# A change to a kernel

A Trainium2 kernel in Tile for eight cores. Each change is traced through the code before it is run; then its result is given, and at the end why.

## The inputs

From the reference program:

~~~python
D_MODEL = 1024
BATCH = 1
SEQ = 1024
DEPTH = 2
D_MIX = 1024
W_GRP = D_MIX // 4
HEAD_DIM = 64
N_HEADS = W_GRP // HEAD_DIM
NSA_DK = 64
CMP_STRIDE = 16
CMP_BLOCK = 2 * CMP_STRIDE
CMP_HIDDEN = 128
SEL_BLOCK = 64
N_SEL = 16
WINDOW = 512
Q_BLOCK = 128
REL_BUCKETS = 32
REL_MAX_EXACT = REL_BUCKETS // 2
REL_MAX_DIST = 128
SGU_CHUNK = 128
CONV_WIDTH = 31
RWKV_LORA = 32
RWKV_GN_EPS = 64e-5
RWKV_SHIFT_W = 3 * W_GRP + 2 * RWKV_LORA
PLE_DIM = 256
NORM_EPS = 1e-6
NEG = -1e30
FORCE = 1e4
PROJ_WIDTHS = [
    W_GRP, NSA_DK, NSA_DK, NSA_DK, NSA_DK, NSA_DK, NSA_DK, 3 * N_HEADS, W_GRP,
    W_GRP, W_GRP, W_GRP,
    W_GRP, W_GRP, W_GRP,
    RWKV_SHIFT_W, W_GRP,
]
N_IN = sum(PROJ_WIDTHS)
kernel_name = "hybrid_nsa_gmlp_conformer_rwkv7_block"
_drawn_inputs = setup_float32
def setup_float32(seed: int = 0) -> dict:
    key = jax.random.key(0)
    ks = iter(jax.random.split(key, 40))
    nrm = lambda shape, s=1.0: s * jax.random.normal(next(ks), shape, jnp.float32)
    D, L, C, H = DEPTH, RWKV_LORA, W_GRP, N_HEADS
    return {
        "x": nrm((BATCH, SEQ, D_MODEL)),
        "p": nrm((DEPTH, BATCH, SEQ, PLE_DIM)),
        "rel_bias": nrm((REL_BUCKETS, N_HEADS), 0.5),
        "w_in": nrm((D, D_MODEL, N_IN), D_MODEL ** -0.5),
        "w_out": nrm((D, D_MIX, D_MODEL), D_MIX ** -0.5),
        "g_pre": 1.0 + nrm((D, D_MODEL), 0.05),
        "g_post": 1.0 + nrm((D, D_MODEL), 0.05),
        "nsa_pos": nrm((D, 2, CMP_BLOCK, NSA_DK), 0.1),
        "nsa_w1": nrm((D, 2, CMP_BLOCK * NSA_DK, CMP_HIDDEN), (CMP_BLOCK * NSA_DK) ** -0.5),
        "nsa_w2": nrm((D, 2, CMP_HIDDEN, NSA_DK), CMP_HIDDEN ** -0.5),
        "sgu_ln_g": 1.0 + nrm((D, C), 0.05),
        "sgu_ln_b": nrm((D, C), 0.02),
        "sgu_w": nrm((D, H, SGU_CHUNK, SGU_CHUNK), SGU_CHUNK ** -0.5),
        "sgu_b": 1.0 + nrm((D, H, SGU_CHUNK), 0.05),
        "conv_w": nrm((D, CONV_WIDTH, C), CONV_WIDTH ** -0.5),
        "conv_b": nrm((D, C), 0.02),
        "conv_ln_g": 1.0 + nrm((D, C), 0.05),
        "conv_ln_b": nrm((D, C), 0.02),
        "conv_pw": nrm((D, C, C), C ** -0.5),
        "conv_pw_b": nrm((D, C), 0.02),
        "rwkv_mu": jax.random.uniform(next(ks), (D, RWKV_SHIFT_W), jnp.float32),
        "rwkv_w0": -2.0 + nrm((D, C), 1.0),
        "rwkv_w_up": nrm((D, L, C), 0.5 * L ** -0.5),
        "rwkv_a0": nrm((D, C), 0.1),
        "rwkv_a_up": nrm((D, L, C), 0.5 * L ** -0.5),
        "rwkv_k_k": 0.85 + nrm((D, C), 0.05),
        "rwkv_k_a": 1.0 + nrm((D, C), 0.05),
        "rwkv_r_k": nrm((D, H, HEAD_DIM), 0.1),
        "rwkv_gn_g": 1.0 + nrm((D, C), 0.05),
        "rwkv_gn_b": nrm((D, C), 0.02),
        "ple_proj": nrm((D, PLE_DIM, D_MODEL), PLE_DIM ** -0.5),
        "ple_gate": nrm((D, D_MODEL, D_MODEL), D_MODEL ** -0.5),
    }
def setup_float32(seed=0):
    import zlib
    import numpy as np
    out = dict(_drawn_inputs(seed))
    spreads = {}
    factors = {'nsa_pos': 3.336,
     'sgu_ln_g': 3.616,
     'sgu_ln_b': 8.0,
     'conv_b': 3.284,
     'conv_ln_b': 6.59,
     'conv_pw_b': 4.051,
     'rwkv_k_k': 3.085,
     'rwkv_gn_b': 4.047}
    for name, (base, spread) in spreads.items():
        noise = np.random.default_rng([zlib.crc32(name.encode()), seed]).standard_normal(out[name].shape)
        drawn = base * np.exp(spread * noise) if base else spread * noise
        out[name] = __import__('jax').numpy.asarray(drawn.astype(out[name].dtype))
    for name, factor in factors.items():
        out[name] = (out[name] * factor).astype(out[name].dtype)
    return out
def setup_inputs():
    return {k: jnp.asarray(v).astype(jnp.bfloat16) for k, v in setup_float32(0).items()}
~~~

## The kernel

This version passes the check below. Parts that the changes do not touch are left out, as marked.

~~~python
import math
import numpy as np
import ml_dtypes
import concourse.bass as bass
import concourse.tile as tile
from concourse import mybir
from concourse.kernels.custom_comms.mesh import tile_mesh_allgather_device
F32 = mybir.dt.float32
BF = mybir.dt.bfloat16
ACT = mybir.ActivationFunctionType
ALU = mybir.AluOpType
AX = mybir.AxisListType
GROUPS = [list(range(8))]
NEG = -1e30
NC = 8
SHIFT = 1040
VL = 2176
E05 = math.exp(-0.5)
GC = math.sqrt(2.0 / math.pi)
def input_shard_spec():
    a = ("core_a", "core_b", "hbm")
    return {"x": (None, a, None), "p": (None, None, a, None)}
def _bucket(n):
    n = np.maximum(n, 0)
    nf = np.maximum(n, 16).astype(np.float32)
    large = 16 + (np.log(nf / np.float32(16)) / np.float32(math.log(8.0)) * np.float32(16)).astype(np.int32)
    large = np.minimum(large, 31)
    return np.where(n < 16, n, large)
def _consts():
    i = np.arange(128)
    s, t = i[:, None], i[None, :]
    ident = (s == t).astype(np.float32)
    anti = (s + t == 127).astype(np.float32)
    m_lt = (s < t).astype(np.float32)
    m_le = (s <= t).astype(np.float32)
    levels = []
    for b in (1, 2, 4, 8, 16, 32, 64):
        levels.append(((s // (2 * b) == t // (2 * b)) & (s % (2 * b) >= b) & (t % (2 * b) < b)).astype(np.float32))
    e = np.arange(VL)
    d = e - SHIFT
    oh = np.zeros((33, VL), np.float32)
    oh[32] = d < 0
    oh[_bucket(d), e] += d >= 0
    wmask = (s >= t).astype(np.float32) * NEG
    shm = (s == t - 1).astype(np.float32) - ident
    mid = (s <= 63).astype(np.float32) * np.ones((128, 128), np.float32)
    c_ex = m_lt - mid
    c_in = m_le - mid
    c_su = (s > t).astype(np.float32)
    w2 = np.stack([(i <= 63), np.ones(128)], 1).astype(np.float32)
    return ident, anti, m_lt, m_le, levels, oh, wmask, shm, c_ex, c_in, c_su, w2
def kernel(tc, ins, outs):
    nc = tc.nc
    bfnp = ml_dtypes.bfloat16
    ident_n, anti_n, m_lt_n, m_le_n, lev_n, oh_n, wmask_n, shm_n, c_ex_n, c_in_n, c_su_n, w2_n = _consts()
    out = outs[0]
    pid = nc.partition_id()
    cb = np.concatenate([m_lt_n, m_le_n, m_lt_n, m_le_n, lev_n[0].T] + lev_n + [wmask_n], 1)
    cba_d = nc.inline_tensor(np.concatenate([ident_n, anti_n, shm_n], 1).astype(bfnp), name="cba")
    cb_d = nc.inline_tensor(cb.astype(bfnp), name="cb")
    cf = np.concatenate([c_ex_n, c_in_n, c_su_n, w2_n], 1)
    cf_d = nc.inline_tensor(cf.astype(np.float32), name="cf")
    oh_d = nc.inline_tensor(oh_n.astype(bfnp), name="oh")
    aug_n = np.zeros((10, 8, 128), np.float32)
    for c in range(8):
        aug_n[c, :] = (7 - np.arange(8) > c)[:, None]
    aug_n[8, 0:6] = 1
    aug_n[9] = NEG
    aug_d = nc.inline_tensor(aug_n.reshape(10, 1024).astype(bfnp), name="aug")
    vec_d = nc.dram_tensor("vec_d", [4, VL], BF)
    from contextlib import ExitStack
    with ExitStack() as es:
        cp = es.enter_context(tc.tile_pool(name="cp", bufs=1))
        wp = es.enter_context(tc.tile_pool(name="wp", bufs=1))
        sp = es.enter_context(tc.tile_pool(name="sp", bufs=1))
        pr_ = es.enter_context(tc.tile_pool(name="pr", bufs=3, space=bass.MemoryType.PSUM))
        pa_ = es.enter_context(tc.tile_pool(name="pa", bufs=1, space=bass.MemoryType.PSUM))
        po = es.enter_context(tc.tile_pool(name="po", bufs=1, space=bass.MemoryType.PSUM))
        pb_ = es.enter_context(tc.tile_pool(name="pb", bufs=1, space=bass.MemoryType.PSUM))
        pw_ = es.enter_context(tc.tile_pool(name="pw", bufs=1, space=bass.MemoryType.PSUM))
        def mr_(shape=(128, 512), dt=F32, name="mr"):
            return alloc(pr_, shape, dt, "r", name, 3)
        aflip = [0]
        def mm(shape=(128, 512), dt=F32, name="mm"):
            aflip[0] ^= 1
            return (ma if aflip[0] else mc)(shape, dt, name)
        def ma(shape=(128, 512), dt=F32, name="mm"):
            return alloc(pa_, shape, dt, "a", name, 1)
        def mc(shape=(128, 512), dt=F32, name="mm"):
            return alloc(pa_, shape, dt, "c", name, 1)
        def mo(shape=(128, 512), dt=F32, name="mo"):
            return alloc(po, shape, dt, "po", name, 1)
        wb = [0]
        def mw(shape=(128, 512), dt=F32, name="mw"):
            wb[0] = 1
            return alloc(pw_, shape, dt, "w", name, 1)
        def mb(shape=(128, 512), dt=F32, name="mb"):
            return alloc(pb_, shape, dt, "b", name, 1)
        ALIAS = {"x1": "every2", "xin": "mix", "tz": "NMQ", "rk": "sq", "DT": "sq", "x1T": "hT", "ysq": "sq", "bon": "lw", "every0": "every2", "mT": "hd", "hal": "kk0", "tc_": "cvt0", "pph": "TT", "zs": "TT", "zm": "NMQ", "swT": "sw", "pT_": "ycT", "k1": "Kt"}
        def t_(shape, dt, name):
            return alloc(sp, shape, dt, ALIAS.get(name, name), name, 1)
        HOP = {"PE": 0.18, "DVE": 0.13, "ACT": 0.13, "POOL": 0.13, "SP": 1.0, "CC": 0.3}
        free = {"PE": 0.0, "DVE": 0.0, "ACT": 0.0, "POOL": 0.0, "SP": 0.0}
        wr, rd = {}, {}
        slots = {}
        dmaq = [0.0]
        outst = []
        lastpool = [None]
        def alloc(pool, shape, dt, tag, name, bufs):
            t = pool.tile(list(shape), dt, tag=tag, name=name) if bufs == 1 else pool.tile(list(shape), dt, tag=tag, bufs=bufs, name=name)
            key = t[:].name
            hist = slots.setdefault(tag, [])
            if len(hist) >= bufs:
                old = hist[-bufs]
                e = max(wr.get(old, (0.0, ""))[0], rd.get(old, 0.0)) + 0.15
                wr[key] = (e, "")
            hist.append(key)
            return t
        def is_ap(x):
            return hasattr(x, "space") and hasattr(x, "name") and hasattr(x, "free_size")
        class Op:
            def __init__(self, eng, name, fn, a, k, pin=True):
                self.t0 = None
                self.eng, self.opname, self.fn, self.a, self.k, self.pin = eng, name, fn, a, k, pin
                aps = [x for x in list(a) + [v for n, v in k.items() if n not in ("accum_out", "out")] if is_ap(x)]
                outs_ = [k[n] for n in ("out", "accum_out") if n in k and is_ap(k[n])]
                if "out" not in k and aps:
                    outs_.append(aps[0])
                    aps = aps[1:]
                self.w, self.r = outs_, aps
                self.wn = [x.name for x in outs_]
                self.rn = [x.name for x in aps]
                self.dur = self.cost()
            def as_(self, t, suffix):
                self.wn = [n + suffix if n == t[:].name else n for n in self.wn]
                return self
            def cost(self):
                if self.eng == "SP":
                    return 0.38
                o = self.w[0] if self.w else None
                e = o.free_size() if o is not None else 0
                if self.eng == "PE":
                    c = e * 0.00052
                    if self.r and self.r[0].dtype == F32:
                        c *= 4
                    return max(c, 0.03)
                ps = any(x.space == bass.MemoryType.PSUM for x in self.w + self.r)
                f4 = ps or any(x.dtype == F32 and x.free_size() > 8 for x in self.w + self.r)
                n_in = max([e] + [x.free_size() for x in self.r])
                if self.eng == "DVE":
                    if self.opname in ("tensor_reduce", "bn_stats", "scalar_tensor_tensor"):
                        return 0.07 + n_in * 0.00105
                    return 0.07 + n_in * (0.00105 if f4 else 0.00052)
                if self.eng == "ACT":
                    return 0.05 + n_in * 0.00085
                if ALU.pow in self.a:
                    return 0.55 if e < 4 else 1.0
                return 0.05 + n_in * (0.0023 if self.opname != "memset" else 0.0005)
            def ready(self):
                t = 0.0
                for n in self.rn:
                    if n in wr:
                        e, g = wr[n]
                        t = max(t, e + (0.0 if g == self.eng else HOP.get(g, 0.0)))
                for n in self.wn:
                    if n in wr:
                        e, g = wr[n]
                        if g != "SP" or self.eng != "SP":
                            t = max(t, e if g == self.eng else e + (0.1 if g else 0.0))
                    if n in rd:
                        t = max(t, rd[n] + 0.1 if self.eng != "PE" else rd[n])
                return t
            def start(self):
                return max(free[self.eng], self.ready())
            def commit(self, s):
                e = s + self.dur
                free[self.eng] = e
                for n in self.rn:
                    rd[n] = max(rd.get(n, 0.0), e)
                if self.eng == "SP":
                    o = self.a[0] if self.a else self.k["out"]
                    src = self.a[1] if len(self.a) > 1 else self.k["in_"]
                    nb = 2.0
                    for d in o.shape:
                        nb *= d
                    inner = src.shape[-1] * 2
                    dur = max(nb / 330e3 * (2.0 if inner <= 256 else 1.0), 0.05)
                    b = max(dmaq[0], s + 1.2)
                    dmaq[0] = b + dur; print("MDL", self.wn, round(s,2), round(b,2), round(b+dur,2))
                    outst.append(b + dur)
                    if len(outst) >= 8:
                        free["SP"] = max(free["SP"], outst[-8])
                    for n in self.wn:
                        wr[n] = (b + dur, "SP")
                    for n in self.rn:
                        rd[n] = max(rd.get(n, 0.0), b + dur)
                    return
                for n in self.wn:
                    wr[n] = (max(e, wr.get(n, (0, ""))[0]), self.eng)
            def emit(self):
                r = self.fn(*self.a, **self.k)
                if self.pin:
                    tc.keep_in_program_order(r)
                if self.eng == "POOL":
                    lastpool[0] = r.ins
        class Gather(Op):
            def __init__(self, out_, in_, stream=None):
                self.t0 = None
                self.eng, self.o, self.i, self.stream = "POOL", out_, in_, stream
                self.wn, self.rn = [out_.name], [in_.name]
                self.dur = 0.1
            def commit(self, s):
                free["POOL"] = s + 0.1
                rd[self.i.name] = max(rd.get(self.i.name, 0.0), s + 1.0)
                nb = 2.0
                for d in self.o.shape:
                    nb *= d
                b = max(dmaq[0], s + 0.6)
                dmaq[0] = b + nb / 360e3
                wr[self.o.name] = (dmaq[0] + 1.3, "CC")
            def emit(self):
                with tc.issue_after(lastpool[0]):
                    tile_mesh_allgather_device(tc, self.o, self.i, "R p f -> S p R f", replica_groups=GROUPS, stream=self.stream)
        def gather(o, i, stream=None):
            return Gather(o, i, stream)
        class need:
            def __init__(self, L, f):
                self.L, self.f = L, f
        class Pin:
            def __init__(self, eng, name):
                self._e, self._n = eng, name
            def __getattr__(self, n):
                f = getattr(self._e, n)
                return lambda *a, **k: Op(self._n, n, f, a, k)
        V, S, G, T, Q = Pin(nc.vector, "DVE"), Pin(nc.scalar, "ACT"), Pin(nc.gpsimd, "POOL"), Pin(nc.tensor, "PE"), Pin(nc.sync, "SP")
        dma = Q.dma_start
        def rsqrt(out_, in_, n):
            yield G.tensor_tensor(out_, in_, mhalf[:, 0:n], ALU.pow)
        x_sb = sp.tile([128, 1024], F32, name="x_sb")
        xin = t_([128, 1024], BF, "xin")
        CB = cp.tile([128, cb.shape[1]], BF, name="CB")
        CBa = cp.tile([128, 384], BF, name="CBa")
        smalls = [cp.tile([74, 128], BF, name=f"small{i}") for i in range(2)]
        IDb = CBa[:, 0:128]
        ANTI = CBa[:, 128:256]
        M_LT, M_LE = CB[:, 0:128], CB[:, 128:256]
        LEV = [CB[:, 640 + 128 * j: 768 + 128 * j] for j in range(7)]
        LEVT = [CB[:, 512:640]]
        rb = cp.tile([33, 4], BF, name="rb")
        ones = cp.tile([128, 128], BF, name="ones")
        mhalf = cp.tile([128, 8], F32, name="mhalf")
        every1 = cp.tile([128, 16, 514], BF, name="every1")
        Sall = cp.tile([128, 8, 2, 64], BF, name="Sall")
        cat = cp.tile([65, 128], BF, name="cat")
        pay = cp.tile([128, 514], BF, name="pay")
        pay2 = cp.tile([128, 384], BF, name="pay2")
        S0 = cp.tile([128, 2, 128], BF, name="S0")
        hid = cp.tile([128, 2, 64], BF, name="hid")
        vc = cp.tile([64, 65], BF, name="vc")
        kcT = cp.tile([97, 64], BF, name="kcT")
        qS = cp.tile([97, 4, 128], BF, name="qS")
        qW = cp.tile([97, 4, 128], BF, name="qW")
        wkS = cp.tile([97, 8, 128], BF, name="wkS")
        wkW = cp.tile([97, 5, 128], BF, name="wkW")
        zE = cp.tile([128, 7, 128], BF, name="zE")
        everyZ = cp.tile([128, 9, 7], BF, name="everyZ")
        zl = cp.tile([128, 7], BF, name="zl")
        halfid = cp.tile([128, 128], BF, name="halfid")
        SM = [cp.tile([128, 74], F32, name=f"sm{i}") for i in range(2)]
        SMB = [cp.tile([128, 74], BF, name=f"smb{i}") for i in range(2)]
        CF = cp.tile([128, cf.shape[1]], F32, name="CF")
        C_EX, C_IN, C_SU, W2 = CF[:, 0:128], CF[:, 128:256], CF[:, 256:384], CF[:, 384:386]
        WMK = CB[:, 1536:1664]
        SHM = CBa[:, 256:384]
        hkR = cp.tile([128, 4, 2, 128], BF, name="hkR")
        hkc_ = cp.tile([64, 4, 128], BF, name="hkc")
        oh_s = wp.tile([33, VL], BF, tag="Wg", name="oh_s")
        vec_s = wp.tile([4, VL], BF, tag="Wp", name="vec_s")
        ROWSA = [("rwkv_k_k", 256), ("rwkv_mu", 832), ("rwkv_k_a", 256)]
        ROWSB = [("rwkv_r_k", 256), ("rwkv_gn_g", 256), ("rwkv_gn_b", 256), ("sgu_ln_g", 256), ("sgu_ln_b", 256),
                 ("conv_ln_g", 256), ("conv_ln_b", 256), ("g_post", 1024)]
        PIECES = (("WR", 0, 2444, 3276), ("WA", 0, 0, 908), ("Wo", 512, 3276, 3532), ("Wo", 0, 1676, 2188),
# ... lines 283 to 285 left out
        LY = [Layer(), Layer()]
# ... lines 287 to 290 left out
        def walloc(L, i, t):
            w = {"WR": 832, "WA": 908, "Wo": 1024, "Wg": 1024}[t]
            if t == "WR":
                big = alloc(wp, [128, 6656], BF, "WR", f"WR{i}", 1)
                L.wt[t] = big[:, 0:8 * 832].rearrange("p (k c) -> p k c", k=8)
            else:
                L.wt[t] = alloc(wp, [128, 8, w], BF, t, f"{t}w{i}", 1)[:]
        def loadw(i, n, step=1):
            L = LY[i]
            t, o, a, b = PIECES[n]
            wsrc = ins["w_in"][i].rearrange("(k p) n -> p k n", p=128)
            for k0 in range(0, 8, step):
                yield dma(L.wt[t][:, k0:k0 + step, o:o + b - a], wsrc[:, k0:k0 + step, a:b])
        def loadrows(i, spec, tag):
            L = LY[i]
            tot = sum(w for _, w in spec)
            rows = alloc(wp, [128, tot], BF, tag, f"{tag}{i}", 1)
            c0 = 0
            for nm, w in spec:
                L.P[nm] = rows[:, c0:c0 + w]
                c0 += w
                a = ins[nm][i]
                src = a.rearrange("a b -> (a b)") if len(a.shape) == 2 else a
                yield dma(L.P[nm], src.unsqueeze(0).to_broadcast([128, src.shape[0]]))
        def load_lora(i):
            lo = alloc(wp, [65, 512], BF, "lora", f"lora{i}", 1)
            yield G.memset(lo[:], 0.0)
            yield dma(lo[0:32, 0:256], ins["rwkv_w_up"][i, :, :])
            yield dma(lo[32:64, 256:512], ins["rwkv_a_up"][i, :, :])
            yield dma(lo[64:65, 0:256], ins["rwkv_w0"][i, :].unsqueeze(0))
            yield dma(lo[64:65, 256:512], ins["rwkv_a0"][i, :].unsqueeze(0))
            LY[i].lo = lo
        def load_w1(i):
            L = LY[i]
            L.w1 = alloc(wp, [128, 32, 128], BF, "w1", f"w1_{i}", 1)
            for a in range(2):
                for q in range(0, 32, 8):
                    yield dma(L.w1[64 * a:64 * a + 64, q:q + 8, :], ins["nsa_w1"][i, a].rearrange("(q d) n -> d q n", d=64)[:, q:q + 8, :])
            L.w2t = cp.tile([128, 2, 64], BF, name=f"w2_{i}")
            yield dma(L.w2t[:], ins["nsa_w2"][i].rearrange("a p d -> p a d"))
            L.pos = t_([64, 64], BF, "pos")
            yield dma(L.pos[:], ins["nsa_pos"][i].rearrange("a q d -> (a q) d"))
        def load_misc(i):
            L = LY[i]
# ... lines 335 to 347 left out
        def load_out(i, which):
            L = LY[i]
            tag, nm = (("Wo", "w_out"), ("Wg", "ple_gate"))[which]
            t = alloc(wp, [128, 8, 1024], BF, tag, f"{nm}{i}", 1)
            for k in range(8):
                yield dma(t[:, k, :], ins[nm][i].rearrange("(k p) n -> p k n", p=128)[:, k, :])
            if which:
                L.Wgt = t
            else:
                L.Wout = t
        def Wc(L, k, c0, c1):
            for (t, o, a, b) in PIECES:
                if a <= c0 and c1 <= b:
                    return L.wt[t][:, k, c0 - a + o:c1 - a + o]
            raise ValueError(c0)
        def proj(L, c0, w, lhs, p_, col=0):
            for k in range(8):
                yield T.matmul(p_[:, col:col + w], lhs(k), Wc(L, k, c0, c0 + w), start=k == 0, stop=k == 7)
            return p_
        def mkgate(L, j, src):
            tt = t_([128, 256], F32, f"gtmp{int(j > 0)}")
            yield S.activation(tt[:], src, ACT.Tanh, scale=0.5)
            yield V.scalar_tensor_tensor(L.gate[:, j, :], tt[:], 1.0, src, ALU.add, ALU.mult)
        def Rgen(i):
            L = LY[i]
            P = L.P
# ... lines 374 to 413 left out
            L.done.add("ex0")
            own = lambda k: hT[:, k, 32:160]
            yield need(L, "ld_WR")
            yield need(L, "ld_rowsA")
# ... lines 418 to 446 left out
            L.done.add("hd")
            plor = mo((64, 128))
            lor = plor[:]
            yield T.matmul(lor, zm[:, 768:832], SHM, start=True, stop=False, skip_group_check=True)
# ... lines 451 to 465 left out
            yield V.tensor_tensor(kk0[:], xk[:, 0:256], P["rwkv_k_k"], ALU.mult)
            pl = mo()
            yield T.matmul(pl[:], cat[:, :], L.lo[:], start=True, stop=True)
            tz = t_([128, 512], F32, "tz")
# ... lines 470 to 483 left out
            yield from rsqrt(rn[:], nrm[:], 4)
            pe = mo()
            yield T.matmul(pe[:, 0:256], C_EX, lw[:], start=True, stop=True)
            yield T.matmul(pe[:, 256:512], C_IN, lw[:], start=True, stop=True)
# ... lines 488 to 514 left out
            TT = t_([128, 2, 4, 128], BF, "TT")
# ... lines 516 to 521 left out
            XX, LT = [], []
            pLs = []
            for s in range(2):
# ... lines 525 to 530 left out
                pLs.append(pL)
            m2 = lambda m: m.unsqueeze(1).to_broadcast([128, 2, 128])
            for s in range(2):
                pL = pLs[s]
# ... lines 535 to 546 left out
            NMQ = t_([128, 4, 3, 128], BF, "NMQ")
            MV = t_([128, 4, 64], BF, "MV")
# ... lines 549 to 552 left out
            DT = t_([128, 2, 128], F32, "DT")
            def nmq(hh):
                j, s = hh // 2, hh % 2
                sl = slice(64 * s, 64 * s + 64)
                p_ = mr_((128, 3, 128))
                yield T.matmul(p_[:, 0, :], TT[sl, j, 2, :], TT[sl, j, 1, :], start=True, stop=True)
                yield T.matmul(p_[:, 1:3, :], TT[sl, j, 3, :], TT[sl, j, 0:2, :], start=True, stop=True)
                yield V.tensor_tensor(NMQ[:, hh].rearrange("p a b -> p (a b)"), p_[:].rearrange("p a b -> p (a b)"), CB[:, 128:512], ALU.mult)
# ... lines 561 to 589 left out
            for lev in range(1, 7):
# ... lines 591 to 600 left out
                for s in range(2):
# ... lines 602 to 610 left out
                    nx = t_([128, 2, 2, 128], BF, f"XX{s}{lev % 2}")
                    f = lambda a: a[:, a0:2].rearrange("p a b c -> p (a b c)")
                    if s == 0:
                        yield V.tensor_tensor(f(nx), f(pxx), f(XX[s]), ALU.add)
# ... lines 615 to 618 left out
                L.done.add(f"X{lev}")
            XTh = lambda hh: XX[hh % 2][:, 1, hh // 2, :]
            pg = [mr_((128, 2, 2, 64)), mr_((128, 2, 2, 64))]
            GH = t_([128, 2, 2, 2, 64], BF, "GH")
            for s in range(2):
# ... lines 624 to 627 left out
                yield (V.tensor_copy if s == 0 else S.copy)(GH[:, s].rearrange("p a b c -> p (a b c)"), pg[s][:].rearrange("p a b c -> p (a b c)"))
            GHh = lambda hh, n: GH[:, hh % 2, hh // 2, n, :]
            L.done.add("GH")
            pa = mr_((128, 2, 2, 64))
# ... lines 632 to 737 left out
        def bonus(i):
            L = LY[i]
# ... lines 740 to 750 left out
            bon = L.bon
            yield G.tensor_tensor(bon[:].rearrange("p (h d) -> p h d", h=4), v_.rearrange("p (h d) -> p h d", h=4),
                            rks[:].unsqueeze(2).to_broadcast([128, 4, 64]), ALU.mult)
            yield G.tensor_tensor(bon[:], bon[:], P["rwkv_gn_b"], ALU.add)
            yield G.tensor_tensor(bon[:], bon[:], L.gate[:, 3, :], ALU.mult)
            L.gg = t_([128, 256], BF, "gg")
            yield G.tensor_tensor(L.gg[:], P["rwkv_gn_g"], L.gate[:, 3, :], ALU.mult)
            L.done.add("bon")
        def lnorm(L, dst, src, gk, bk, eps, nm):
            st = t_([128, 6], F32, nm + "st")
            yield V.bn_stats(st[:], src)
            ag = t_([128, 2], F32, nm + "ag")
            yield V.bn_aggr(ag[:], st[:])
            ve = t_([128, 1], F32, nm + "ve")
            yield V.tensor_scalar(ve[:], ag[:, 1:2], eps, None, ALU.add)
            rv = t_([128, 1], F32, nm + "rv")
            yield from rsqrt(rv[:], ve[:], 1)
            t0 = t_([128, 256], BF, nm + "t0")
            yield V.tensor_scalar(t0[:], src, ag[:, 0:1], rv[:], ALU.subtract, ALU.mult)
            yield V.tensor_tensor(t0[:], t0[:], L.P[gk], ALU.mult)
            yield V.tensor_tensor(dst, t0[:], L.P[bk], ALU.add)
        def F1gen(i):
            L = LY[i]
            P = L.P
            yield need(L, "hT")
            hT = L.hT
            own = lambda k: hT[:, k, 32:160]
            yield need(L, "ld_WA")
            WA = L.wt["WA"]
            pk = mm((128, 384))
            for (c0, w, col) in ((256, 128, 0), (384, 64, 128), (512, 64, 256)):
                for k in range(8):
                    yield T.matmul(pk[0:w, col:col + 128], WA[:, k, c0:c0 + w], own(k), start=k == 0, stop=k == 7)
            yield S.copy(pay[:, 0:128], pk[:, 0:128])
            yield S.copy(pay[0:64, 128:384], pk[0:64, 128:384])
            pv = yield from proj(L, 448, 460, own, mm())
            yield S.copy(pay[:, 384:448], pv[:, 0:64])
            yield S.copy(pay[:, 449:513], pv[:, 128:192])
            yield gather(every1[:, 7:15, :], pay[:], stream="kv")
            L.done.add("kv")
            thg = t_([128, 12], F32, "thg")
            yield S.activation(thg[:], pv[:, 192:204], ACT.Tanh, scale=0.5)
            gts = t_([128, 4, 3], F32, "gts")
            yield from mkgate(L, 0, pv[:, 204:460])
            yield V.tensor_scalar(gts[:].rearrange("p h b -> p (h b)"), thg[:], 1.0, 0.5, ALU.add, ALU.mult)
            pq = mm((64, 4, 128))
            for hh in range(4):
                for k in range(8):
                    yield T.matmul(pq[:, hh, :], WA[:, k, 64 * hh:64 * hh + 64], own(k), start=k == 0, stop=k == 7)
            yield S.mul(qS[0:64], pq[:], 0.125)
            yield V.tensor_copy(qW[0:64], qS[0:64])
            L.done.add("WAfree")
            L.gts = gts
            L.done.add("F1a")
        def attn_tools(L, mk, sfx):
            IDB4 = IDb.unsqueeze(1).to_broadcast([128, 4, 128])
            gts = L.gts
            def neg_rows(mx, q):
                nm = t_([128, 4], BF, "nm" + sfx)
                yield V.tensor_scalar(nm[:], mx, -1e29, -1.0, ALU.max, ALU.mult)
                pr = mk((97, 4, 128))
                for hh in range(4):
                    yield T.matmul(pr[96:97, hh, :], nm[:, hh:hh + 1], IDb, start=True, stop=True)
                yield S.copy(q[96:97].rearrange("p a b -> p (a b)"), pr[96:97].rearrange("p a b -> p (a b)"))
            def finish(po_, br, dst):
                den = t_([128, 4], F32, "den" + sfx)
                yield V.tensor_scalar(den[:], po_[:, :, 64], 1e-30, None, ALU.max)
                yield V.reciprocal(den[:], den[:])
                yield V.tensor_tensor(den[:], den[:], gts[:, :, br], ALU.mult)
                yield V.tensor_tensor(dst, po_[:, :, 0:64], den[:].unsqueeze(2).to_broadcast([128, 4, 64]), ALU.mult)
            def hk(hs, j):
                a = hkR[:, hs, j, :]
                return a.rearrange("p a b -> p (a b)") if hs.stop - hs.start == 1 else a
            def smax(q, kt, nch, spans, mx_):
                for (heads, half, m0, m1) in spans:
                    pm = mk((128, 4, 128))
                    if len(heads) == 1:
                        hh = heads[0]
                        near = [m for m in (nch - 2, nch - 1) if m0 <= m < m1]
                        yield T.matmul(pm[:, 0:m1 - m0], q[0:66, hh, :], kt[0:66, m0:m1, :], start=True, stop=not near)
                        for m in near:
                            yield T.matmul(pm[:, m - m0, :], hk(slice(hh, hh + 1), nch - 1 - m), ANTI, start=False, stop=m == near[-1])
                        yield V.tensor_reduce(mx_[:, hh, half:half + 1], pm[:, 0:m1 - m0].rearrange("p a b -> p (a b)"), AX.X, ALU.max)
                    else:
                        yield T.matmul(pm[:], IDb, WMK.unsqueeze(1).to_broadcast([128, 4, 128]), start=True, stop=False, skip_group_check=True)
                        for hh in heads:
                            yield T.matmul(pm[:, hh, :], q[0:66, hh, :], kt[0:66, m0, :], start=False, stop=hh == 3, skip_group_check=True)
                        yield V.tensor_reduce(mx_[:, :, half], pm[:], AX.X, ALU.max)
            def sexp(br, q, kt, vchunk, nch, pob, dst, mks):
                prev = None
                def pv_(pT, m):
                    for hh in range(4):
                        yield T.matmul(pob[:, hh, :], pT[:, hh, :], vchunk(m), start=(m == 0 and hh == 0),
                                 stop=(m == nch - 1 and hh == 3), skip_group_check=True)
                for m in range(nch):
                    pc = mks[m % len(mks)]((128, 4, 128))
                    j = nch - 1 - m
                    pre = j <= 1 or (nch == 5 and j == 4)
                    if j <= 1:
                        yield T.matmul(pc[:], ANTI, hk(slice(0, 4), j), start=True, stop=False)
                    elif pre:
                        yield T.matmul(pc[:], WMK, IDB4, start=True, stop=False)
                    yield T.matmul(pc[:], kt[:, m, :], q[:], start=not pre, stop=True)
                    pT = alloc(sp, [128, 4, 128], BF, "pT" + sfx, "pT" + sfx, 2)
                    yield S.activation(pT[:], pc[:], ACT.Exp)
                    if prev is not None:
                        yield from pv_(*prev)
                    prev = (pT, m)
                yield from pv_(*prev)
                yield from finish(pob, br, dst)
            return neg_rows, finish, smax, sexp
        def SELgen(i):
            L = LY[i]
            yield need(L, "F1a")
            neg_rows, finish, smax, sexp = attn_tools(L, ma, "s")
            yield V.tensor_copy(wkS[0:64], every1[0:64, bass.ds(pid, 8), 128:256])
            wvS = t_([128, 8, 65], BF, "wvS")
            yield G.tensor_copy(wvS[:], every1[:, bass.ds(pid, 8), 384:449])
            yield need(LY[0], "hk0")
            mx8 = t_([128, 4, 2], F32, "mx8")
            mx = t_([128, 4], F32, "mx")
            yield from smax(qS, wkS, 8, [((hh,), half, 4 * half, 4 * half + 4) for hh in range(4) for half in range(2)], mx8)
            yield V.tensor_reduce(mx[:], mx8[:], AX.X, ALU.max)
            yield from neg_rows(mx[:], qS)
            L.ys = t_([128, 4, 64], F32, "yt")
            yield from sexp(1, qS, wkS, lambda m: wvS[:, m, :], 8, mo((128, 4, 65)), L.ys[:], [ma, mw] if "F2b" in L.done else [ma])
            wb[0] = 0
            L.done.add("sel")
        def CWgen(i):
            L = LY[i]
            yield need(L, "F1a")
            neg_rows, finish, smax, sexp = attn_tools(L, mc, "c")
            yield need(L, "ld_w1")
            pos = L.pos
            pt = mc((128, 64), BF)
            yield T.transpose(pt[0:64, 0:64], pos[:, :], CBa[0:64, 0:64])
            yield S.copy(every1[0:64, 15, 0:32], pt[0:64, 0:32])
            pt2 = mc((128, 64))
            yield T.matmul(pt2[64:128, 0:32], pos[:, :], CBa[0:64, 32:64], start=True, stop=True)
            yield S.copy(every1[64:128, 15, 0:32], pt2[64:128, 0:32])
            hz = t_([128, 2, 64], F32, "hz")
            hth = t_([128, 2, 64], F32, "hth")
            posb = t_([128, 2], F32, "posb")
            w1, w2t = L.w1, L.w2t
            for a in range(2):
                sl = slice(64 * a, 64 * a + 64)
                ph = mc((128, 2, 72))
                kv = every1[sl, 7:16, 0:128].rearrange("p r (n q) -> p r n q", q=16)
                for part in range(2):
                    for q in range(16):
                        yield T.matmul(ph[:, part], w1[sl, 16 * part + q, :], kv[:, :, :, q], start=q == 0, stop=q == 15)
                yield V.tensor_copy(posb[:, a:a + 1], ph[:, 0, 64:65])
                yield V.tensor_tensor(posb[:, a:a + 1], posb[:, a:a + 1], ph[:, 1, 65:66], ALU.add)
                yield V.tensor_scalar(hz[:, a, 0:63], ph[:, 0, 0:63], posb[:, a:a + 1], None, ALU.add)
                yield V.tensor_tensor(hz[:, a, 0:63], hz[:, a, 0:63], ph[:, 1, 1:64], ALU.add)
                yield S.activation(hth[:, a, 0:63], hz[:, a, 0:63], ACT.Tanh, scale=0.5)
                yield V.scalar_tensor_tensor(hid[:, a, 0:63], hth[:, a, 0:63], 1.0, hz[:, a, 0:63], ALU.add, ALU.mult)
            yield S.copy(wkW[0:64], every1[0:64, 3:16][:, bass.ds(pid, 5), 256:384])
            wv = t_([128, 5, 65], BF, "wv")
            yield G.tensor_copy(wv[:], every1[:, 3:16][:, bass.ds(pid, 5), 449:514])
            pkc = mc((128, 128))
            yield T.matmul(pkc[0:64, 0:64], w2t[:, 0, :], hid[:, 0, :], start=True, stop=True)
            yield T.matmul(pkc[0:64, 64:128], hid[:, 1, :], w2t[:, 1, :], start=True, stop=True)
            yield S.mul(kcT[0:64, :], pkc[0:64, 0:64], 0.5)
            yield S.mul(vc[:, 0:64], pkc[0:64, 64:128], 0.5)
            L.done.add("hid")
            yield need(LY[0], "hk0")
            J64 = CBa[0:64, 192:256]
            hkc = hkc_
            pm = mc((128, 4, 64))
            for hh in range(4):
                yield T.matmul(pm[:, hh, :], qS[0:64, hh, :], kcT[0:64, :], start=True, stop=False)
                yield T.matmul(pm[:, hh, :], hkc[:, hh, :], J64, start=False, stop=True)
            mxc = t_([128, 4], F32, "mxc")
            yield V.tensor_reduce(mxc[:], pm[:], AX.X, ALU.max)
            yield from neg_rows(mxc[:], qW)
            pc = mc((128, 512))
            yield T.matmul(pc[0:64, :], J64, hkc[:].rearrange("p h t -> p (h t)"), start=True, stop=False)
            yield T.matmul(pc[0:64, :], kcT[:], qW[:].rearrange("p h t -> p (h t)"), start=False, stop=True)
            ptc = t_([64, 4, 128], BF, "ptc")
            yield S.activation(ptc[:].rearrange("p h t -> p (h t)"), pc[0:64, :], ACT.Exp)
            poc = mc((128, 4, 65))
            for hh in range(4):
                yield T.matmul(poc[:, hh, :], ptc[:, hh, :], vc[:], start=True, stop=True)
            ya = t_([128, 4, 64], F32, "ya")
            yw = t_([128, 4, 64], F32, "yw")
            yield from finish(poc, 0, ya[:])
            mxw = t_([128, 4, 2], F32, "mxw")
            mx = t_([128, 4], F32, "mxc")
            spw = [((hh,), 0, 1, 5) for hh in range(4)] + [((0, 1, 2, 3), 1, 0, 1)]
            yield from smax(qW, wkW, 5, spw, mxw)
            yield V.tensor_reduce(mx[:], mxw[:], AX.X, ALU.max)
            yield from neg_rows(mx[:], qW)
            yield need(L, "mix")
            yield from sexp(2, qW, wkW, lambda m: wv[:, m, :], 5, mc((128, 4, 65)), yw[:], [mr_])
            yield V.tensor_tensor(ya[:], ya[:], yw[:], ALU.add)
            yield need(L, "sel")
            yield V.tensor_tensor(ya[:], ya[:], L.ys[:], ALU.add)
            yield V.tensor_tensor(L.mix[:, 0:256], ya[:].rearrange("p h d -> p (h d)"), L.gate[:, 0, :], ALU.mult)
            L.done.add("F1")
        def F2gen(i):
            L = LY[i]
            P = L.P
            yield need(L, "hT")
            hT = L.hT
            own = lambda k: hT[:, k, 32:160]
            yield need(L, "ld_Wo")
            pzd = yield from proj(L, 3276, 256, own, mb())
            yield from mkgate(L, 3, pzd[:, 0:256])
            L.done.add("zd")
            yield need(L, "halo")
            xc = t_([128, 2, 160], BF, "xc")
            for c in range(2):
                gl = mb((128, 2, 160))
                for n in range(2):
                    c0 = 1676 + 256 * n + 128 * c
                    for k in range(8):
                        yield T.matmul(gl[:, n, :], Wc(L, k, c0, c0 + 128), hT[:, k, :], start=k == 0, stop=k == 7)
                tt = t_([128, 160], F32, "ctmp")
                yield S.activation(tt[:], gl[:, 1, :], ACT.Tanh, scale=0.5)
                yield V.scalar_tensor_tensor(xc[:, c, :], tt[:], 1.0, gl[:, 0, :], ALU.add, ALU.mult)
            L.done.add("lo0")
            if i == 0:
                yield need(L, "ld_sm1")
                yield from smprep(1)
                L.done.add("sm1")
            yield need(L, "dg")
            yield need(L, "ld_misc")
            dg = L.dg
            pcv = mb((128, 256))
            for c in range(2):
                cs = slice(128 * c, 128 * c + 128)
                yield T.matmul(pcv[:, cs], ones[0:1, :], P["conv_b"][:, cs], start=True, stop=False)
                for tap in range(31):
                    yield T.matmul(pcv[:, cs], xc[:, c, 2 + tap:130 + tap], dg[:, c, tap, :], start=False, stop=tap == 30)
            L.done.add("dgfree")
            yc = t_([128, 256], BF, "yc")
            yield from lnorm(L, yc[:], pcv[:, 0:256], "conv_ln_g", "conv_ln_b", 1e-5, "cv")
            pt = mb((128, 2, 128), BF)
            for k in range(2):
                yield T.transpose(pt[:, k, :], L.pin[:, 128 * k:128 * k + 128], IDb)
            pT_ = t_([128, 2, 128], BF, "pT_")
            yield S.copy(pT_[:].rearrange("p a b -> p (a b)"), pt[:].rearrange("p a b -> p (a b)"))
            yield need(L, "ex2b")
            L.pph = t_([128, 1024], BF, "pph")
            for n in range(2):
                q_ = mb()
                for k in range(2):
                    yield T.matmul(q_[:], pT_[:, k, :], L.Wp[:, k, 512 * n:512 * n + 512], start=k == 0, stop=k == 1)
                yield S.mul(L.pph[:, 512 * n:512 * n + 512], q_[:], 0.5)
            tc_ = t_([128, 256], BF, "tc_")
            yield S.activation(tc_[:], yc[:], ACT.Tanh, scale=0.5)
# ... lines 1003 to 1015 left out
        def F2bgen(i):
            L = LY[i]
            P = L.P
            yield need(L, "hT")
            yield need(L, "zd")
            hT = L.hT
            own = lambda k: hT[:, k, 32:160]
            yield need(L, "ld_misc")
            pt = mw((128, 4, 128), BF)
            for hh in range(4):
                yield T.transpose(pt[:, hh, :], L.sw[:, hh, :], IDb)
            swT = t_([128, 4, 128], BF, "swT")
            yield V.tensor_tensor(swT[:], pt[:], M_LE.unsqueeze(1).to_broadcast([128, 4, 128]), ALU.mult)
            wb[0] = 0
            yield need(L, "ld_Wg")
            pz = mw()
            yield from proj(L, 908, 256, own, pz, 0)
            yield from proj(L, 1164, 256, own, pz, 256)
# ... lines 1034 to 1036 left out
            yield S.copy(uvr, pz[:])
            wb[0] = 0
            pg_ = mw()
            yield from proj(L, 1420, 256, own, pg_, 0)
            yield V.tensor_scalar(sqv, sqv, 0.044715, 1.0, ALU.mult, ALU.add)
# ... lines 1042 to 1047 left out
            yield from mkgate(L, 2, pg_[:, 256:512])
            wb[0] = 0
            L.done.add("g2")
            L.done.add("lo1")
            yield need(L, "ld_misc")
            vn = t_([128, 256], BF, "vn")
            yield from lnorm(L, vn[:], uv[:, 256:512], "sgu_ln_g", "sgu_ln_b", 4e-5, "sg")
            psv = mw((128, 256))
            for hh in range(4):
                yield T.matmul(psv[:, 64 * hh:64 * hh + 64], swT[:, hh, :], vn[:, 64 * hh:64 * hh + 64], start=True, stop=True)
            yb = t_([128, 256], BF, "yb")
            for hh in range(4):
                hs = slice(64 * hh, 64 * hh + 64)
                yield V.scalar_tensor_tensor(yb[:, hs], psv[:, hs], SM[i][:, 8 + hh:9 + hh], uv[:, hs], ALU.add, ALU.mult)
            wb[0] = 0
            yield G.tensor_tensor(L.mix[:, 256:512], yb[:], L.gate[:, 1, :], ALU.mult)
            L.done.add("F2b")
        def F3gen(i):
            L = LY[i]
            yield need(L, "F2")
            yield need(L, "F2b")
            yield need(L, "sel")
            yield need(L, "ld_out")
            L.os_ = [mo(), mb()]
            L.mT = t_([128, 8, 128], BF, "mT")
            order = [2, 3, 4, 5, 6, 7, 0, 1]
            for g in range(4):
# ... lines 1075 to 1077 left out
                if g == 3:
                    yield need(L, "F1")
                pt = ma((128, 2, 128), BF)
                for n, k in enumerate(ks):
                    yield T.transpose(pt[:, n, :], L.mix[:, 128 * k:128 * k + 128], IDb)
# ... lines 1083 to 1088 left out
        def smprep(i):
            pt = mb((128, 128), BF)
            yield T.transpose(pt[:, 0:74], smalls[i][:, :], CBa[0:74, 0:74])
            yield V.tensor_copy(SM[i][:], pt[:, 0:74])
            yield V.tensor_copy(SMB[i][:], pt[:, 0:74])
# ... lines 1094 to 1111 left out
        def PGgen():
# ... lines 1113 to 1121 left out
            yield V.memset(every1[:, 15, :], 0.0)
            for t in (qS, qW):
                yield G.memset(t[64:96], 0.0)
            for t in (wkS, wkW):
                yield V.memset(t[64:96], 0.0)
            LY0.done.add("msq")
            yield G.memset(kcT[64:96], 0.0)
            yield G.memset(kcT[96:97, :], 1.0)
            for t in (wkS, wkW):
                yield V.memset(t[96:97], 1.0)
            yield G.memset(pay2[:], 0.0)
# ... lines 1133 to 1137 left out
        def DGgen(i):
            L = LY[i]
# ... lines 1140 to 1152 left out
        def Dgen():
            A, B = LY[0], LY[1]
            def smalls_(i):
                small = smalls[i]
                yield dma(small[0:8, :], ins["g_pre"][i, :].rearrange("(k p) -> k p", p=128))
                yield dma(small[8:12, :], ins["sgu_b"][i, :, :])
                yield dma(small[12:43, :], ins["conv_w"][i, :, 0:128])
                yield dma(small[43:74, :], ins["conv_w"][i, :, 128:256])
            def weave(big, small, n=1):
                small = list(small)
                for b in big:
                    yield b
                    for _ in range(n):
                        if small:
                            yield small.pop(0)
                yield from small
# ... lines 1169 to 1183 left out
            def augs():
                for t in (qS, qW):
                    yield dma(t[65:66].rearrange("p a b -> p (a b)"), aug_d[9:10, 0:512])
                for t, n in ((wkS, 0), (wkW, 3)):
                    f = t[:].rearrange("p a b -> p (a b)")
                    yield dma(f[64:65], aug_d[8:9, 128 * n:])
                    yield dma(f[65:66], aug_d[bass.ds(pid, 1), 128 * n:])
# ... lines 1191 to 1194 left out
            def vecs():
                yield dma(vec_d[:, :], vec_s[:])
                yield dma(hkR[:].rearrange("p h j t -> p h (j t)"), bass.AP(vec_d, SHIFT - 127, [[1, 128], [VL, 4], [1, 256]]))
                yield dma(hkc_[:], bass.AP(vec_d, pid * 128 + (SHIFT - 1039), [[16, 64], [VL, 4], [1, 128]]))
                for t in (qS, qW):
                    yield dma(t[64:65], bass.AP(vec_d, SHIFT + 512, [[1, 1], [VL, 4], [1, 128]]))
            yield from weave(loadw(0, 2, 2), vecs(), 2)
# ... lines 1202 to 1252 left out
        def chain(*gs):
            for g in gs:
                yield from g
        def SELall():
            for i in range(2):
                yield from SELgen(i)
        def CWall():
            for i in range(2):
                yield from CWgen(i)
        def F1all():
            for i in range(2):
                yield need(LY[i], "hT")
                yield from F1gen(i)
        def F2all():
            for i in range(2):
                yield need(LY[i], "hT")
                yield from F2gen(i)
        def F2ball():
            for i in range(2):
                yield from F2bgen(i)
        def Rall():
            for i in range(2):
                yield from Rgen(i)
# ... lines 1276 to 1279 left out
        def fetch(n):
            try:
                pend[n] = next(streams[n][0])
            except StopIteration:
                alive[n], pend[n] = False, None
        hist = []
        def warm(g, st_):
            if wb[0]:
                return
            while hist and hist[0][0] < st_ - 3.4:
                hist.pop(0)
            lack = 4608 - sum(c for _, c in hist)
            n = min(int(0.9 * g / 0.27), max(int(lack / 512), 0), 9)
            if n:
                wps = alloc(pw_, [128, 512], F32, "w", "wps", 1)
                hist.append((st_, 512 * n))
            for _ in range(n):
                tc.keep_in_program_order(nc.tensor.matmul(wps[:].rearrange("p (a b) -> p a b", a=4), IDb, ones[:].unsqueeze(1).to_broadcast([128, 4, 128]), start=True, stop=True))
        AGE = 0.15
        for n in range(len(streams)):
            fetch(n)
        while any(alive):
# ... lines 1302 to 1318 left out
            op = pend[n]
            if op.eng == "PE" and st_ - free["PE"] > 0.3 and "x" in LY[0].done:
                warm(st_ - free["PE"], st_)
            if op.eng == "PE":
                hist.append((st_, op.w[0].free_size() * op.r[0].shape[0] / 128))
            op.emit()
            op.commit(st_); (op.eng != "SP") and print("MOP", op.eng, op.wn, round(st_,2), round(st_+op.dur,2))
            fetch(n)
~~~

## The check

Each version is built for the chip and then run in the instruction-level simulator with its race detector on. The run must end, and the outputs must be finite and agree with the reference within bounds. A version can fail by a data race, a semaphore race, a deadlock, NaN or inf, wrong values, a read of memory that it has not written, or a refusal by the build. The simulator fills memory that was never written with NaN and refuses most reads of bytes that still belong to an earlier tile. Tile gives a tile its slot at its first write; tiles of one tag take their slots in the order in which the code first writes them, while other ready work may be reordered; a deadlock over slots is found when the kernel is built.

## Change 1, to the kernel above

~~~diff
--- before.py
+++ after.py
@@ -99,7 +99,7 @@
         ALIAS = {"x1": "every2", "xin": "mix", "tz": "NMQ", "rk": "sq", "DT": "sq", "x1T": "hT", "ysq": "sq", "bon": "lw", "every0": "every2", "mT": "hd", "hal": "kk0", "tc_": "cvt0", "pph": "TT", "zs": "TT", "zm": "NMQ", "swT": "sw", "pT_": "ycT", "k1": "Kt"}
         def t_(shape, dt, name):
             return alloc(sp, shape, dt, ALIAS.get(name, name), name, 1)
-        HOP = {"PE": 0.18, "DVE": 0.13, "ACT": 0.13, "POOL": 0.13, "SP": 1.0, "CC": 0.3}
+        HOP = {"PE": 0.2, "DVE": 0.17, "ACT": 0.18, "POOL": 0.12, "SP": 1.0, "CC": 0.3}
         free = {"PE": 0.0, "DVE": 0.0, "ACT": 0.0, "POOL": 0.0, "SP": 0.0}
         wr, rd = {}, {}
         slots = {}
~~~

### Trace

1. The diff has one hunk with one line, the dict `HOP`. PE goes 0.18 to 0.2, DVE 0.13 to 0.17, ACT 0.13 to 0.18 and POOL 0.13 to 0.12; SP and CC are unchanged. No tile, tag, bank, semaphore, shape or index is named. `HOP` is used in `Op.ready`.

2. What does the number reach? `t = max(t, e + (0.0 if g == self.eng else HOP.get(g, 0.0)))` gives `ready`, then `start`, then the pick of `op = pend[n]`. Keys match the engine strings, so no lookup changes. Example: a DVE op reading a PSUM result that ends at 10.00 was ready at 10.18 and is now ready at 10.20. An ACT result at 10.00 feeds PE at 10.18 instead of 10.13. Only the interleaving of streams and the number of `warm` matmuls can move. Order inside a stream is fixed by its generator. The pick itself, lines 1302 to 1318, is left out.

3. Can a moved order create an unordered access? Semaphores come from Tile, out of the emitted order, and none is written by hand here. A different legal order gets its own waits. The remaining hazards include a read emitted before its write, and two streams crossing on a one-slot tag.

4. Read before write: SEL reads `gts`, `qS` and CW reads `qW`. Both begin with `yield need(L, "F1a")`, and F1 adds "F1a" after `S.mul(qS...)` and `tensor_copy(qW...)`. `hkR` reads in both come after `need(LY[0], "hk0")`. `L.ys` in CW comes after `need(L, "sel")`. `every1` is read after the gather because the gather is yielded before "F1a". SEL writes `qS[96:97]` while CW reads `qS[0:64]`, which are disjoint. These orders are flags, not times.

5. Layer 1 overwriting layer 0: F1 writes `pay`, `qS` and `qW` again only after `need(LY[i], "hT")` of layer 1. F3 asks for "F2", "F2b", "sel" and, at g == 3, "F1", so attention of layer 0 has been emitted before its last mix transposes. The lines producing the next `hT` are left out.

6. Tags "a" and "c": in layer 0 F1's `mm` flips `pk` to a, `pv` to c, `pq` to a, and in layer 1 the other way round. Their last readers precede "F1a". SEL then holds "a" alone and CW holds "c" alone. F3 takes `ma` only after "sel". No crossing follows from the times.

7. Tag `gtmp1` is used by F2 (j = 3) and F2b (j = 1, 2). Could F2b's Tanh take the slot with its DVE read queued before F2's? F2b has `need(L, "zd")`, added after F2's `mkgate` was yielded whole. That closes it.

8. Tag "w": F2b sets `wb[0] = 1` in `mw`, and `warm` returns on it. SEL uses `mw` only when `"F2b" in L.done`. However, SEL also executes `wb[0] = 0` at its end, even when it used only `ma`. If F2b then stands between matmuls of `pz`, a `wps` allocated by `warm` would wait for `pz`, whose remaining matmuls lie behind it on PE: a deadlock. This requires SEL to end inside one projection of F2b, and a modelled PE gap above 0.3 there. Inside `proj`, matmuls on one engine add no hop (`g == self.eng`), so a gap between them is unlikely. Possible, not shown.

9. Tag "po": Rgen's `plor`, `pl`, `pe` share one slot with SEL's `mo((128, 4, 65))`, held from m = 0 to `finish`. A Rgen first write between SEL's matmuls would close a cycle on PE. No printed flag separates them. Rgen's printed uses follow `hd` early, while SEL waits for the kv gather (at least about 1.9 in the model after issue), eight `smax` spans and `neg_rows`. Shifts of 0.02 to 0.05 per hop accumulate over long chains to perhaps a microsecond, yet both chains stretch alike. Whether later, left-out Rgen lines call `mo` is not visible.

10. Tag "r": CW's `[mr_]` starts after `need(L, "mix")`; its place in Rgen is left out. In the printed lines, tag "b" is used by F2 and `smprep`, with F3's `mb` after "F2". `pph` over TT waits for "ex2b". These are flags again.

11. `warm`: `n` is capped at 9 and writes only `wps`, which nobody reads. A new count changes no value.

12. Forecast: no data path is changed and most sharing is fenced by flags. The riskiest access is SEL's "po" tile against Rgen's, held apart by model time only, with the "w" reset second; a failure would be a slot deadlock at build. Small hop shifts make that unlikely, and a pass is expected.

Verdict before the run: it passes the check (chance of passing: 77 in 100).

### Result

The version deadlocked.

~~~text
concourse.bass_interp.DeadlockException: Deadlock detected!
Tile oall0_3117 (needed by I-3120, InstRemoteDMABroadcastHostgenTriggerAnt from custom_comms/mesh.py::135) is waiting for a slot of tag 'Wo' of pool 'wp' (bufs=1); all of that tag's slots are held by w_out1_2395.
Tile wps_2864 (needed by I-2865, InstMatmult from kernel.py::1297) is waiting for a slot of tag 'w' of pool 'pw' (bufs=1); all of that tag's slots are held by mw_2834.
If the tiles on a line above must be live at the same time, raise bufs= for their tag or give some of them another tag.
Core 0, ins I-2866, InstMatmult from kernel.py::201 deadlocked waiting for instruction I-2865, InstMatmult from kernel.py::1297 to start in instruction I-2866
Core 0, ins I-2867, InstMatmult from kernel.py::201 deadlocked waiting for instruction I-2866, InstMatmult from kernel.py::201 to start in instruction I-2867
Core 0, ins I-2869, InstTensorCopy from kernel.py::201 deadlocked waiting for instruction I-2866, InstMatmult from kernel.py::201 to complete in instruction I-2869
Core 0, ins I-2875, InstMatmult from kernel.py::1297 deadlocked waiting for instruction I-2865, InstMatmult from kernel.py::1297 to start in instruction I-2875
Core 0, ins I-2875, InstMatmult from kernel.py::1297 deadlocked waiting for instruction I-2871, InstMatmult from kernel.py::201 to start in instruction I-2875
Core 0, ins I-2876, InstMatmult from kernel.py::201 deadlocked waiting for instructio
~~~

## Trying a fix

Step 8 found this: wps_2864, written by I-2865, waits for tag "w" while mw_2834 is unfinished, and matmul I-2866 queues behind it. SEL's unconditional `wb[0] = 0` reopened `warm`; the new HOP times likely moved it there. SEL must clear only its own hold.

~~~diff
--- before.py
+++ after.py
@@ -874,6 +874,8 @@
             yield from neg_rows(mx[:], qS)
             L.ys = t_([128, 4, 64], F32, "yt")
-            yield from sexp(1, qS, wkS, lambda m: wvS[:, m, :], 8, mo((128, 4, 65)), L.ys[:], [ma, mw] if "F2b" in L.done else [ma])
-            wb[0] = 0
+            own_w = "F2b" in L.done
+            yield from sexp(1, qS, wkS, lambda m: wvS[:, m, :], 8, mo((128, 4, 65)), L.ys[:], [ma, mw] if own_w else [ma])
+            if own_w:
+                wb[0] = 0
             L.done.add("sel")
         def CWgen(i):
~~~

When SEL takes only `ma`, the flag stays with F2b until its own reset, so `warm` cannot write `wps` inside an F2b projection. When SEL takes `mw`, F2b has finished and the reset is SEL's own. The patch adds no tile. The number of warm matmuls changes, which can shift the modelled ready time of a later "w" tile slightly. The remaining risks are a left-out user of `wb` and a hidden cycle on tag "po". Chance of passing: 85 in 100.

The patched version passed the check.

The run confirms that clearing the flag only when SEL took `mw` removes the deadlock and that the changed `HOP` values can stay; the patched version was not run on a chip. The patch changes what is emitted only if `wb[0]` was 1 when SEL cleared it without having taken `mw`, so the pass shows that the clear fell inside another stream's hold. The message names no stream; that the hold was F2b's is read from the printed code, the only other printed user of `mw`. The message's line on `oall0_3117` and tag "Wo" went away with the same patch, which leaves that tag as it was. The patch gives up only warm matmuls during F2b's holds.

## Why change 1 failed

`warm` may write the one slot of tag "w" only when every PE instruction that the current tile's release depends on, directly or through another engine's queue, has already been emitted. Pinned PE order turns any later one into a cycle. `wb[0]` stands for that rule only if a stream clears it after its own `mw` tile has been read. Before the change these lines were protected by the old emission order alone, in which no warm matmul was emitted while the release of F2b's tile still depended on a later PE instruction.

On a chip. The build stops while the instructions are being ordered, so no program exists and nothing reaches a chip.

The trace in hindsight. Step 8 found the fault and then priced it too low. It restricted the danger to "inside one projection of F2b", argued from `g == self.eng` that a gap there is unlikely, and called it "Possible, not shown". The slot is held for longer than the projection matmuls: F2b's `pt` tile waits for `V.tensor_tensor(swT[:], ...)`, `pz` for `S.copy(uvr, pz[:])`, and `psv` for four `scalar_tensor_tensor` reads. Gaps on PE also come from other streams: `warm` is called before whichever PE op is picked, so any PE op with `st_ - free["PE"] > 0.3` can trigger it once "x" is in `LY[0].done`, if `n` comes out above zero.

Step 2 was too narrow in saying that only the interleaving and the number of `warm` matmuls can move: `[ma, mw] if "F2b" in L.done else [ma]` lets the order also choose SEL's tiles, and so whether SEL's clear is its own.

Step 12 ranked the "po" tile above this one on model time alone, and the patched version passed with the "po" tile left as it was. The check available beforehand was ownership: two streams write one flag, and SELgen can clear it without having set it.

To carry over. When a change shifts only the modelled times that order the streams, check each shared flag guarding a one-slot tag for a stream that can clear it without having set it; unless something else keeps that clear out of the other stream's hold, the place is safe only by the old order.
